# A change to a kernel

A Trainium2 kernel in Tile for eight cores. Each change is traced through the code before it is run; then its result is given, and at the end why.

## The inputs

From the reference program:

~~~python
D_MODEL = 1024
BATCH = 1
SEQ = 512
DEPTH = 2
N_A_LAYERS = DEPTH // 2
N_B_LAYERS = DEPTH - N_A_LAYERS
D_SSM = D_MODEL
SSM_GROUP = 16
N_GROUPS = D_SSM // SSM_GROUP
STATE = 64
N_HEADS = 16
HEAD_DIM = 64
D_ATT = N_HEADS * HEAD_DIM
D_FF = 2816
CONV_W = 3
Q_BLOCK = 128
EPS = 1e-6
DT_MIN = 1e-3
DT_MAX = 1e-1
kernel_name = "yoco_s5_stickbreaking_convffn"
_drawn_inputs = setup_float32
def setup_float32(seed: int = 0) -> dict:
    key = jax.random.key(0)
    ks = jax.random.split(key, 24)
    f32 = jnp.float32
    nrm = lambda k, shape, s: jax.random.normal(k, shape, f32) * s
    n_idx = jnp.arange(STATE, dtype=f32)
    return {
        "x": jax.random.normal(ks[0], (BATCH, SEQ, D_MODEL), f32),
        "norm_mix": 1.0 + nrm(ks[1], (DEPTH, D_MODEL), 0.02),
        "norm_ffn": 1.0 + nrm(ks[2], (DEPTH, D_MODEL), 0.02),
        "norm_kv": 1.0 + nrm(ks[3], (D_MODEL,), 0.02),
        "norm_final": 1.0 + nrm(ks[4], (D_MODEL,), 0.02),
        "ssm_w_in": nrm(ks[5], (N_A_LAYERS, D_MODEL, D_SSM), D_MODEL ** -0.5),
        "ssm_a_re": -0.5 * jnp.exp(nrm(ks[6], (N_A_LAYERS, N_GROUPS, STATE), 0.05)),
        "ssm_a_im": math.pi * n_idx + nrm(ks[7], (N_A_LAYERS, N_GROUPS, STATE), 0.01),
        "ssm_log_dt": jax.random.uniform(ks[8], (N_A_LAYERS, N_GROUPS), f32,
                                         minval=math.log(DT_MIN), maxval=math.log(DT_MAX)),
        "ssm_b_re": nrm(ks[9], (N_A_LAYERS, N_GROUPS, STATE, SSM_GROUP), (2 * SSM_GROUP) ** -0.5),
        "ssm_b_im": nrm(ks[10], (N_A_LAYERS, N_GROUPS, STATE, SSM_GROUP), (2 * SSM_GROUP) ** -0.5),
        "ssm_c_re": nrm(ks[11], (N_A_LAYERS, N_GROUPS, SSM_GROUP, STATE), (2 * STATE) ** -0.5),
        "ssm_c_im": nrm(ks[12], (N_A_LAYERS, N_GROUPS, SSM_GROUP, STATE), (2 * STATE) ** -0.5),
        "ssm_d": nrm(ks[13], (N_A_LAYERS, N_GROUPS, SSM_GROUP), 1.0),
        "ssm_w_glu": nrm(ks[14], (N_A_LAYERS, D_SSM, 2 * D_MODEL), D_SSM ** -0.5),
        "kv_w": nrm(ks[15], (D_MODEL, 2 * D_ATT), D_MODEL ** -0.5),
        "attn_w_q": nrm(ks[16], (N_B_LAYERS, D_MODEL, D_ATT), D_MODEL ** -0.5),
        "attn_w_o": nrm(ks[17], (N_B_LAYERS, D_ATT, D_MODEL), D_ATT ** -0.5),
        "ffn_w_up": nrm(ks[18], (DEPTH, D_MODEL, 2 * D_FF), D_MODEL ** -0.5),
        "ffn_conv_w": nrm(ks[19], (DEPTH, CONV_W, 1, D_FF), CONV_W ** -0.5),
        "ffn_conv_b": nrm(ks[20], (DEPTH, D_FF), 0.01),
        "ffn_w_down": nrm(ks[21], (DEPTH, D_FF, D_MODEL), D_FF ** -0.5),
    }
def setup_float32(seed=0):
    import zlib
    import numpy as np
    out = dict(_drawn_inputs(seed))
    spreads = {}
    factors = {'norm_mix': 5.397,
     'norm_ffn': 2.792,
     'norm_kv': 5.365,
     'norm_final': 2.871,
     'ssm_a_re': 8.0,
     'ssm_b_re': 3.203,
     'ssm_b_im': 3.168,
     'ssm_c_re': 3.215,
     'ssm_c_im': 3.161,
     'ffn_conv_b': 8.0}
    for name, (base, spread) in spreads.items():
        noise = np.random.default_rng([zlib.crc32(name.encode()), seed]).standard_normal(out[name].shape)
        drawn = base * np.exp(spread * noise) if base else spread * noise
        out[name] = __import__('jax').numpy.asarray(drawn.astype(out[name].dtype))
    for name, factor in factors.items():
        out[name] = (out[name] * factor).astype(out[name].dtype)
    return out
def setup_inputs():
    return {k: jnp.asarray(v).astype(jnp.bfloat16) for k, v in setup_float32(0).items()}
~~~

## The kernel

This version passes the check below. Parts that the changes do not touch are left out, as marked.

~~~python
import math
from contextlib import ExitStack
import numpy as np
import concourse.bass as bass
from concourse import mybir
G8 = [list(range(8))]
ACT = mybir.ActivationFunctionType
ALU = mybir.AluOpType
BF = mybir.dt.bfloat16
F32 = mybir.dt.float32
HF = mybir.dt.float16
AX8 = ("core_a", "core_b", "hbm")
TWO_PI = 6.2831845
MAGIC = 12582912.0
def input_shard_spec():
    return {
        "ssm_w_in": (None, None, AX8),
        "ssm_a_re": (None, AX8, None),
        "ssm_a_im": (None, AX8, None),
        "ssm_log_dt": (None, AX8),
        "ssm_b_re": (None, AX8, None, None),
        "ssm_b_im": (None, AX8, None, None),
        "ssm_c_re": (None, AX8, None, None),
        "ssm_c_im": (None, AX8, None, None),
        "ssm_d": (None, AX8, None),
        "attn_w_q": (None, None, AX8),
        "ffn_conv_w": (None, None, None, AX8),
        "ffn_conv_b": (None, AX8),
        "ffn_w_down": (None, AX8, None),
    }
def _consts():
    p = np.arange(128)
    ident = np.eye(128)
    bmask = (p[:, None] // 16 == p[None, :] // 16).astype(np.float32)
    tri = -(p[:, None] >= p[None, :]).astype(np.float32)
    ones = -np.ones((128, 128), np.float32)
    cm = (p[:, None] < p[None, :]).astype(np.float32)
    bm = np.where(cm > 0, 0.0, -60000.0)
    perm = np.zeros((128, 128))
    perm[p[:64] + 64, p[:64]] = 1
# ... lines 41 to 47 stand in the diff
    sgn = np.where(p < 64, 1.0, -1.0)[:, None]
# ... lines 49 to 55 stand in the diff
    out = outs[0]
    b16_np, f32_np = _consts()
    b16_d = nc.inline_tensor(b16_np, name="cst_b16")
    f32_d = nc.inline_tensor(f32_np, name="cst_f32")
    NF = f32_np.shape[1]
    pid = nc.sync.partition_id()
    with tc.sbuf_pool(name="sb", bufs=1) as sb:
        def T(shape, dt, name, tag=None, bufs=1):
            if tag is None:
                return sb.tile(shape, dt, name=name)
            return sb.tile(shape, dt, name=name, tag=tag, bufs=bufs)
        ET = mybir.EngineType
        cur = [None, None]
        stack = ExitStack()
        def scratch(name, engines=()):
            stack.close()
            if name:
                cur[0] = stack.enter_context(tc.sbuf_pool(name=name, bufs=1, reuse_waits="tile"))
                cur[1] = stack.enter_context(tc.psum_pool(name="p" + name, bufs=1, reuse_waits="tile"))
                stack.enter_context(tc.manual_schedule(engines=set(engines)))
        scratch("sc1", (ET.Pool, ET.SP, ET.PE, ET.DVE, ET.Activation))
        def S(shape, dt, name, tag=None, bufs=1):
            if tag is None:
                return cur[0].tile(shape, dt, name=name)
            return cur[0].tile(shape, dt, name=name, tag=tag, bufs=bufs)
        def PS(tag, shape=(128, 512), dt=F32, bufs=None):
            return cur[1].tile(list(shape), dt, name=tag, tag=tag, bufs=bufs or {"mm": 6, "acc": 2, "tr": 2, "b4": 1}[tag])
        V, A, P, TE, SY = nc.vector, nc.scalar, nc.gpsimd, nc.tensor, nc.sync
        cf = T([128, NF], F32, "cf")
        cb = T([128, 896], HF, "cb")
        x0 = T([64, 1024], BF, "x0")
        ldt = T([128, 8], BF, "ldt")
        rowsA, rowsN, rowsB = T([16, 128], BF, "rowsA"), T([16, 128], BF, "rowsN"), T([24, 128], BF, "rowsB")
        bst = T([128, 2, 8, 16], BF, "bst")
        cnat = T([128, 192], BF, "cnat")
        win = T([128, 8, 128], BF, "win")
        dcol = T([128, 1], BF, "dcol")
        crow = T([8, 352], BF, "crow")
        wglu = T([128, 8, 2048], BF, "wglu")
        xr = [T([128, 256], BF, f"xr{h}") for h in range(2)]
        wup = [T([128, 8, 2, 352], BF, f"wup{l}") for l in range(2)]
        wdn = [T([128, 3, 1024], BF, f"wdn{l}") for l in range(2)]
        wq = T([128, 8, 128], BF, "wq")
        wkv = T([128, 8, 2, 128], BF, "wkv")
        wo = T([128, 8, 1024], BF, "wo")
        gfin = T([128, 256], BF, "gfin")
        warm = T([128, 1], F32, "warm")
# ... lines 103 to 139 stand in the diff
            SY.dma_start(out=rowsB[16:24, :], in_=ins["norm_kv"].rearrange("(k c) -> k c", c=128))
# ... lines 141 to 152 stand in the diff
                    SY.dma_start(out=wup[l][:, k, 0, :], in_=src[:, k, bass.ds(pid * 352, 352)])
                    SY.dma_start(out=wup[l][:, k, 1, :], in_=src[:, k, bass.ds(pid * 352 + 2816, 352)])
                for i in range(3):
                    n = 128 if i < 2 else 96
                    for c in range(0, 1024, 512):
                        SY.dma_start(out=wdn[l][0:n, i, c:c + 512], in_=ins["ffn_w_down"][l, 128 * i:128 * i + n, c:c + 512])
            load_ffn(0)
            kvs = ins["kv_w"].rearrange("(k p) c -> p k c", p=128)
            qsrc = ins["attn_w_q"][0].rearrange("(k p) c -> p k c", p=128)
            for k in range(0, 8, 2):
                SY.dma_start(out=wq[:, k:k + 2, :], in_=qsrc[:, k:k + 2, :])
                SY.dma_start(out=wkv[:, k:k + 2, 0, :], in_=kvs[:, k:k + 2, bass.ds(pid * 128, 128)])
                SY.dma_start(out=wkv[:, k:k + 2, 1, :], in_=kvs[:, k:k + 2, bass.ds(pid * 128 + 1024, 128)])
            SY.dma_start(out=cb[:, 384:896], in_=b16_d[:, 384:896])
            for k in range(8):
                for c in range(0, 1024, 512):
                    SY.dma_start(out=wo[:, k, c:c + 512], in_=ins["attn_w_o"][0, 128 * k:128 * k + 128, c:c + 512])
            load_ffn(1)
            for j in range(4):
# ... lines 172 to 194 stand in the diff
                inc = cc.remote_dma_broadcast_einops(dst[:], src, remote_sem=cc.sems[0], repeat="R p f -> S p R f")
                cc.wait_inc(cc.sems[0], inc, acquire=[dst[:]])
            return dst
        def alltoall(src, shape, pattern, name, sizes=None, tag=None, stream=None):
            dst = S(shape, HF, name, tag, 2)
            with tc.collective(replica_groups=G8, shared_outs=[dst[:]], sems=1, stream=stream) as cc:
                inc = cc.remote_dma_broadcast_einops(dst[:], src, remote_sem=cc.sems[0], rearrange=pattern, sizes=sizes)
                cc.wait_inc(cc.sems[0], inc, acquire=[dst[:]])
            return dst
        R, RN = T([128, 16], F32, "R"), T([128, 16], F32, "RN")
        pt = PS("tr")
        TE.matmul(pt[:, 0:16], rowsA[:, :], ident[0:16, 0:16], start=True, stop=True)
        V.tensor_copy(R[:], pt[:, 0:16])
        are, aim = R[:, 0:8], R[:, 8:16]
        g_nm0, g_nm1 = RN[:, 0:8], RN[:, 8:16]
        R2 = T([128, 24], F32, "R2")
        g_nf0, g_nf1, g_kv = (R2[:, 8 * i:8 * i + 8] for i in range(3))
        g_nf = [g_nf0, g_nf1]
        cwt = T([128, 3, 8], F32, "cwt")
        def late_rows():
            pt = PS("tr")
            TE.matmul(pt[:, 0:24], rowsB[:, :], ident[0:24, 0:24], start=True, stop=True)
            V.tensor_copy(R2[:], pt[:, 0:24])
            pt = PS("tr")
            for i in range(3):
                n = 128 if i < 2 else 96
                TE.matmul(pt[0:n, 8 * i:8 * i + 8], crow[:, 128 * i:128 * i + n], ident[0:8, 0:8], start=True, stop=True, skip_group_check=True)
            V.tensor_copy(cwt[:, 0:2, :], pt[:, 0:16].rearrange("p (a b) -> p a b", a=2))
            V.tensor_copy(cwt[0:96, 2, :], pt[0:96, 16:24])
        def heat(n, tag="tr"):
            wt = PS(tag)
            for _ in range(n):
                TE.matmul(wt[:, 0:384], ident, cb[:, 0:384], start=True, stop=True)
        sq, f_, am, p1, p2 = (S([128, 2, 8], F32, n) for n in ("sq", "f", "am", "p1", "p2"))
        den = S([128, 8], F32, "den")
        araim = R[:, 0:16].rearrange("p (v g) -> p v g", v=2)
        V.tensor_tensor(sq[:], araim, araim, ALU.mult)
        V.tensor_tensor(den[:], sq[:, 0], sq[:, 1], ALU.add)
        V.reciprocal(den[:], den[:])
        dt_ = S([128, 8], F32, "dt_")
        A.activation(dt_[:], ldt[:], ACT.Exp)
        ar, th = S([128, 8], F32, "ar"), S([128, 8], F32, "th")
        V.scalar_tensor_tensor(th[:], aim, 1.0 / (2 * math.pi), dt_[:], op0=ALU.mult, op1=ALU.mult)
        V.tensor_tensor(ar[:], are, dt_[:], ALU.mult)
        shk, shc = [128, 9, 8], [128, 8, 64]
# ... lines 240 to 265 stand in the diff
            A.activation(cs[:, 1], ang[:], ACT.Sin, scale=TWO_PI)
            A.activation(ab[:], ang[:], ACT.Abs)
# ... lines 268 to 281 stand in the diff
        XYc = S([128, 2, 8, 16], HF, "XYc")
        A.activation(XYc[:, 0].rearrange("p g h -> p (g h)"), ptc[:, 0:128], ACT.Copy, scale=sgn)
# ... lines 284 to 294 stand in the diff
        V.tensor_tensor(p2[:], am[:], aim.unsqueeze(1).to_broadcast([128, 2, 8]), ALU.mult)
# ... lines 296 to 301 stand in the diff
            V.tensor_tensor(mt[:], bst[:], f_[:, v, :].unsqueeze(1).unsqueeze(3).to_broadcast([128, 2, 8, 16]), ALU.mult)
        V.tensor_tensor(XY[:, 0], m1[:, 0], m2[:, 1], ALU.add)
        V.tensor_tensor(XY[:, 1], m1[:, 1], m2[:, 0], ALU.subtract)
        def ks(a, k):
            return a.unsqueeze(1).to_broadcast([128, k, 8, 16])
        def kg(v, k):
            return ARh[:, v, 0:k, :].unsqueeze(3).to_broadcast([128, k, 8, 16])
# ... lines 309 to 354 stand in the diff
                j = half * 4 + jj
                for e in range(2):
                    TE.matmul(pk[:, jj * 128:jj * 128 + 128].rearrange("p (a e h) -> p a e h", e=2, h=16)[:, :, e, :],
                              XY[:, 0].rearrange("p g h -> p (g h)"),
# ... lines 359 to 365 stand in the diff
                TE.matmul(px[:, :, :, e, :], perm, CA[0][:, kk:kk + 3, :, 32 * e:32 * e + 16], start=(e == 0), stop=True, skip_group_check=True)
# ... lines 367 to 402 stand in the diff
            P.tensor_tensor(wks[:], wkv[:, :, 0, :], g_kv.unsqueeze(2).to_broadcast([128, 8, 128]), ALU.mult)
            P.tensor_tensor(wvs[:], wkv[:, :, 1, :], g_kv.unsqueeze(2).to_broadcast([128, 8, 128]), ALU.mult)
        def rowpack(lhs, w, base, pz, c0):
            for k in range(8):
                for j in range(4):
                    TE.matmul(pz[32 * j:32 * j + 32, c0:c0 + 256], lhs(k), w[:, k, base + 256 * j:base + 256 * j + 256],
                              start=(k == 0), stop=(k == 7), skip_group_check=True)
        gz, sqs, hbs, hv, rss = {}, {}, {}, {}, {}
# ... lines 411 to 417 stand in the diff
            A.activation(sg[:], z[:, 256:512], ACT.Tanh, scale=0.5)
            V.scalar_tensor_tensor(sg[:], sg[:], 1.0, z[:, 0:256], op0=ALU.add, op1=ALU.mult)
            x1 = T([128, 256], F32, f"x1{h}")
            V.scalar_tensor_tensor(x1[:], sg[:], 0.5, xr[h][:], op0=ALU.mult, op1=ALU.add)
            xs[h] = x1
        def nsq(h, name):
            junk = S([128, 256], HF, "junk" + name, "junk", 2)
            ss = T([128, 1], F32, "ss" + name)
            A.activation(junk[:], xs[h][:], ACT.Square, accum_out=ss[:])
            sqs[h] = ss
        def nsel(h, name):
            pt = PS("tr")
            TE.matmul(pt[:, 0:1], sel32, sqs[h][:], start=True, stop=True)
            nt = T([128, 2], F32, "nt" + name)
            V.tensor_scalar(nt[:, 0:1], pt[:, 0:1], 1.0 / 1024, 1e-6, op0=ALU.mult, op1=ALU.add)
            P.tensor_tensor(nt[:, 1:2], nt[:, 0:1], mhalf, ALU.pow)
            rss[h] = nt[:, 1:2]
        def nhb(h, name):
            hb = T([128, 256], HF, "hb" + name)
            V.tensor_scalar(hb[:], xs[h][:], rss[h], None, op0=ALU.mult)
            hbs[h] = hb
        def ngo(h, name, gain):
            pt = PS("tr", (128, 1024), HF)
            for b in range(2):
                TE.transpose(pt[:, 128 * b:128 * b + 128], hbs[h][:, 128 * b:128 * b + 128], ident)
            hT = T([128, 8, 32], HF, "hT" + name)
            o = hT[:].rearrange("p (j b) t -> p j b t", j=4)
            i = pt[:, 0:256].rearrange("p (b j t) -> p j b t", b=2, j=4)
            if gain is None:
                V.tensor_copy(o, i)
            else:
                V.tensor_tensor(o, i, gain.rearrange("p (j b) -> p j b", j=4).unsqueeze(3).to_broadcast([128, 4, 2, 32]), ALU.mult)
            g = allgather(hT[:].rearrange("p k t -> p (k t)"), "g" + name, 256, "gx", stream=h)
# ... lines 451 to 454 left out
        def upmm(l, h, i, v):
            n = 128 if i < 2 else 96
            gus[l, h, i, v] = PS("mm")
            for k in range(8):
                TE.matmul(gus[l, h, i, v][0:n, 0:256].rearrange("p (r t) -> p r t", r=8),
                          wup[l][:, k, v, 128 * i:128 * i + n], hv[h][:, :, k, :],
                          start=(k == 0), stop=(k == 7), skip_group_check=True)
        def upg(l, h, i):
# ... lines 463 to 469 left out
            A.copy(gs[0:n, 2:258], gus[l, h, i, 0][0:n, 0:256])
            gss[l, h, i] = gs
        def upc(l, h, i):
# ... lines 473 to 476 left out
            V.tensor_scalar(ac[0:n], gs[0:n, 2:258], c(2), cwt[0:n, i, 6 + l:7 + l], op0=ALU.mult, op1=ALU.add)
            V.scalar_tensor_tensor(ac[0:n], gs[0:n, 1:257], c(1), ac[0:n], op0=ALU.mult, op1=ALU.add)
            V.scalar_tensor_tensor(ac[0:n], gs[0:n, 0:256], c(0), ac[0:n], op0=ALU.mult, op1=ALU.add)
            A.activation(ac[0:n], ac[0:n], ACT.Silu)
            acs[l, h, i] = ac
        def upm(l, h, i):
            n = 128 if i < 2 else 96
            at = S([128, 256], HF, f"at{l}{h}{i}", "at", 6)
# ... lines 485 to 493 left out
        def down(l, h, c, own=None):
            if own is not None:
                part = own[:].rearrange("p (j a) c -> p j a c", a=2)
            else:
                if c == 0:
                    parts[l, h] = S([128, 4, 2, 256], HF, f"part{l}{h}", "part", 2)
                part = parts[l, h][:, 2 * c:2 * c + 2]
            for a in range(2):
                pd = PS("mm")
                for i in range(3):
                    n = 128 if i < 2 else 96
                    TE.matmul(pd[:], acts[l, h, i][0:n, 128 * a:128 * a + 128],
                              wdn[l][0:n, i, 512 * c:512 * c + 512], start=(i == 0), stop=(i == 2))
                eng = V.tensor_copy if a else A.copy
                eng(part[:, :, a, :], pd[:].rearrange("p (j c) -> p j c", j=2))
        def send(l, h):
            rvs[l, h] = alltoall(parts[l, h][:].rearrange("p j a c -> p (j a c)"), [128, 8, 256], "R (S t) (q c) -> S (q t) R c",
                                 f"rv{l}{h}", sizes={"q": 8, "t": 16}, tag="rv", stream=h)
        def summ(l, h, q0=0, q1=128):
            if q0 == 0:
                sms[h] = PS("mm")
            sm = sms[h]
            for r in range(8):
                TE.matmul(sm[q0:q1, 0:256], ident[q0:q1, q0:q1], rvs[l, h][q0:q1, r, :], start=(r == 0), stop=(r == 7), skip_group_check=True)
# ... lines 518 to 520 left out
            V.tensor_tensor(xn[:], sm[:, 0:256], xs[h][:], ALU.add)
            xs[h] = xn
        kT = T([128, 512], HF, "kT")
        vv = T([128, 4, 128], HF, "vv")
        qTs, zs, Ls, vTs, ops, obs = {}, {}, {}, {}, {}, {}
        def proj(h, w, pz, c0):
            for k in range(8):
                TE.matmul(pz[:, c0:c0 + 256].rearrange("p (r t) -> p r t", r=8), w[:, k, :], hv[h][:, :, k, :],
                          start=(k == 0), stop=(k == 7), skip_group_check=True)
        def qproj(h):
            qp = PS("mm")
            proj(h, wqs, qp, 0)
            qTs[h] = T([128, 256], HF, f"qT{h}")
            A.mul(qTs[h][:], qp[:, 0:256], 0.125)
        def kproj(h):
            kp = PS("mm")
            proj(h, wks, kp, 0)
            V.tensor_copy(kT[:, 256 * h:256 * h + 256], kp[:, 0:256])
        def vproj(h):
            vp = PS("mm")
            proj(h, wvs, vp, 0)
            vTs[h] = T([128, 256], HF, f"vT{h}")
            A.copy(vTs[h][:], vp[:, 0:256])
        def vtr(h):
            pt = PS("tr", (128, 1024), HF)
            for a in range(2):
                TE.transpose(pt[:, 128 * a:128 * a + 128], vTs[h][:, 128 * a:128 * a + 128], ident)
            V.tensor_copy(vv[:, 2 * h:2 * h + 2, :], pt[:, 0:256].rearrange("p (a c) -> p a c", a=2))
        def diag2(ap):
            return ap.rearrange("p (b c) -> p b c", c=128)[:, 0::2, :]
        def score(h, n, q):
            z = PS("mm")
# ... lines 553 to 558 left out
            TE.matmul(z[:, 0:256], kk[:, s0:s0 + 128], qq, start=True, stop=True, skip_group_check=True)
            TE.matmul(z[:, 256:wd], kk[:, s0 + 128:s0 + 256], qq[:, 128:256] if dg else qq, start=False, stop=True, skip_group_check=True)
            nm = f"{h}{n}{q}"
            L = S([128, 512], HF, "L" + nm, "L", 6)
            A.activation(L[:, 0:wd], z[:, 0:wd], ACT.Softplus)
            Ls[h, n, q] = L
        def maskL(h, n):
            L = Ls[h, n, h]
            if True:
                V.scalar_tensor_tensor(diag2(L[:, 0:384]), diag2(L[:, 0:384]), 60000.0, cmask.unsqueeze(1).to_broadcast([128, 2, 128]), op0=ALU.min, op1=ALU.mult)
        def weigh(h, n, q):
# ... lines 570 to 572 left out
            def acc(o, w, r):
                TE.matmul(o, w, r, start=False, stop=True, skip_group_check=True)
            if dg:
                acc(diag2(z[:, 0:384]), ident, bneg.unsqueeze(1).to_broadcast([128, 2, 128]))
            acc(z[:, 0:wd], tri, L[:, 0:wd])
            if dg:
                acc(z[:, 128:256], mones, L[:, 256:384])
            else:
                acc(z[:, 0:256], mones, L[:, 256:512])
                L1 = Ls[h, n, 1]
                acc(z[:].rearrange("p (e t) -> p e t", e=2), mones, L1[:, 0:256].unsqueeze(1).to_broadcast([128, 2, 256]))
                acc(z[:].rearrange("p (e t) -> p e t", e=2)[:, :, 128:256], mones, L1[:, 256:384].unsqueeze(1).to_broadcast([128, 2, 128]))
            w = S([128, 512], HF, f"w{h}{n}{q}", "w", 4)
            A.activation(w[:, 0:wd], z[:, 0:wd], ACT.Exp)
            return w
        def apply(h, n, q, w, first, last):
            if (h, 0) not in ops:
                ops[h, 0] = PS("tr")
            o = ops[h, 0][64 * n:64 * n + 64, :]
            vn = vv[:, :, 64 * n:64 * n + 64]
            TE.matmul(o[:, 0:256], vn[:, 2 * q, :], w[:, 0:256], start=first, stop=False, skip_group_check=True)
            if q == h:
                TE.matmul(o[:, 128:256], vn[:, 2 * q + 1, :], w[:, 256:384], start=False, stop=last, skip_group_check=True)
# ... lines 596 to 723 left out
        with tc.collective(replica_groups=G8, shared_outs=[dst[:]], sems=2, stream=1) as cc:
            for c in range(2):
                down(1, 1, c, pt2[c])
                inc = cc.remote_dma_broadcast_einops(dst[64 * c:64 * c + 64], pt2[c][:].rearrange("p j c -> p (j c)"), remote_sem=cc.sems[c],
                                                     rearrange="R (S t) (q c) -> S (q t) R c", sizes={"q": 4, "t": 16})
            for c in range(2):
                cc.wait_inc(cc.sems[c], inc, acquire=[dst[64 * c:64 * c + 64]])
# ... lines 731 to 737 left out
~~~

## The check

Each version is built for the chip and then run in the instruction-level simulator with its race detector on. The run must end, and the outputs must be finite and agree with the reference within bounds. A version can fail by a data race, a semaphore race, a deadlock, NaN or inf, wrong values, a read of memory that it has not written, or a refusal by the build. The simulator fills memory that was never written with NaN and refuses most reads of bytes that still belong to an earlier tile. Tile gives a tile its slot at its first write; tiles of one tag take their slots in the order in which the code first writes them, while other ready work may be reordered; a deadlock over slots is found when the kernel is built.

## Change 1, to the kernel above

~~~diff
--- before.py
+++ after.py
@@ -41,7 +41,6 @@
     perm[p[:64], p[:64] + 64] = -1
     b16 = np.concatenate([ident, bmask, perm, tri, ones, cm, bm], 1)
     b16 = b16.astype(np.float16)
-    sel64 = (p[:, None] % 64 == p[None, :] % 64).astype(np.float32)
     sel32 = (p[:, None] % 32 == p[None, :] % 32).astype(np.float32)
     kv = np.tile(np.arange(9)[None, :], (128, 1))
     cv = np.tile((8 * np.arange(64))[None, :], (128, 1))
@@ -49,7 +48,7 @@
     even = ((p // 16) % 2 == 0).astype(np.float32)[:, None]
     hpi = np.full((128, 1), math.pi / 2)
     mhalf = np.full((128, 1), -0.5)
-    f32 = np.concatenate([sel64, sel32, kv, cv, sgn, -sgn, even, 1 - even, -even, even - 1, hpi, mhalf], 1)
+    f32 = np.concatenate([kv, cv, sgn, -sgn, even, 1 - even, hpi, mhalf, sel32], 1)
     return b16, f32.astype(np.float32)
 def kernel(tc, ins, outs):
     nc = tc.nc
@@ -103,37 +102,36 @@
         V.memset(warm[:], 0.0)
         CA = [S([128, 9, 4, 48], HF, f"CA{i}") for i in range(2)]
         mm_ = [S([128, 8, 64], HF, f"m{i}") for i in range(2)]
-        rho = S([128, 8, 64], F32, "rho")
+        rho = S([128, 8, 32], F32, "rho")
         V.memset(rho[:, :, 0:1], 0.0)
         for i in range(2):
             V.memset(CA[i][:, :, :, 16:32], 0.0)
             V.memset(mm_[i][:, :, 0:1], 0.0)
+        A.dma_start(out=rowsA[0:8, :], in_=ins["ssm_a_re"][0].unsqueeze(1).to_broadcast([8, 2, 64]))
+        A.dma_start(out=rowsA[8:16, :], in_=ins["ssm_a_im"][0].unsqueeze(1).to_broadcast([8, 2, 64]))
         A.activation(warm[:], warm[:], ACT.Exp)
+        P.dma_start(out=cb[:, 0:384], in_=b16_d[:, 0:384])
+        P.dma_start(out=ldt[:], in_=ins["ssm_log_dt"][:, :].to_broadcast([128, 8]))
         for h in range(2):
             SY.dma_start(out=x0[32 * h:32 * h + 32, :], in_=ins["x"][0, bass.ds(pid * 32 + 256 * h, 32), :])
-        A.dma_start(out=cb[:, 0:384], in_=b16_d[:, 0:384])
-        A.dma_start(out=rowsA[0:8, :], in_=ins["ssm_a_re"][0].unsqueeze(1).to_broadcast([8, 2, 64]))
-        A.dma_start(out=rowsA[8:16, :], in_=ins["ssm_a_im"][0].unsqueeze(1).to_broadcast([8, 2, 64]))
-        A.dma_start(out=rowsN[:], in_=ins["norm_mix"].rearrange("l (k c) -> (l k) c", c=128))
-        P.dma_start(out=ldt[:], in_=ins["ssm_log_dt"][:, :].to_broadcast([128, 8]))
-        SY.dma_start(out=cf[:], in_=f32_d[:, :])
+        P.dma_start(out=cf[:, 0:79], in_=f32_d[:, 0:79])
+        P.dma_start(out=rowsN[:], in_=ins["norm_mix"].rearrange("l (k c) -> (l k) c", c=128))
         bre = ins["ssm_b_re"][0].rearrange("g p h -> p g h")
         bim = ins["ssm_b_im"][0].rearrange("g p h -> p g h")
         P.dma_start(out=cnat[:, 0:64], in_=ins["ssm_c_re"][0].rearrange("g h p -> (g h) p"))
         P.dma_start(out=cnat[:, 64:128], in_=ins["ssm_c_im"][0].rearrange("g h p -> (g h) p"))
-        P.dma_start(out=bst[0:64, 0], in_=bre)
-        P.dma_start(out=bst[64:128, 0], in_=bim)
-        P.dma_start(out=bst[0:64, 1], in_=bim)
-        P.dma_start(out=bst[64:128, 1], in_=bre)
-        SY.dma_start(out=dcol[:], in_=ins["ssm_d"][0].rearrange("g h -> (g h)").unsqueeze(1))
+        SY.dma_start(out=bst[0:64, 0], in_=bre)
+        SY.dma_start(out=bst[64:128, 0], in_=bim)
+        SY.dma_start(out=bst[0:64, 1], in_=bim)
+        SY.dma_start(out=bst[64:128, 1], in_=bre)
         wsrc = ins["ssm_w_in"][0].rearrange("(k p) c -> p k c", p=128)
         for k in range(0, 8, 4):
             SY.dma_start(out=win[:, k:k + 4, :], in_=wsrc[:, k:k + 4, :])
+        SY.dma_start(out=dcol[:], in_=ins["ssm_d"][0].rearrange("g h -> (g h)").unsqueeze(1))
         def load_glu(k, c, n):
             return SY.dma_start(out=wglu[:, k, c:c + n], in_=ins["ssm_w_glu"][0, 128 * k:128 * k + 128, c:c + n])
         for k in range(2):
-            for c in range(0, 2048, 1024):
-                load_glu(k, c, 1024)
+            load_glu(k, 0, 1024)
         def load_rest(gate):
             d = SY.dma_start(out=rowsB[0:16, :], in_=ins["norm_ffn"].rearrange("l (k c) -> (l k) c", c=128))
             tc.add_manual_dep(d.ins, gate, mybir.DependencyInfo(mybir.DependencyClass.Sync, mybir.DependencyReason.DATA), reason="after the first gather")
@@ -141,12 +139,17 @@
             SY.dma_start(out=crow[0:6, :], in_=ins["ffn_conv_w"].rearrange("l t o c -> (l t o) c"))
             SY.dma_start(out=crow[6:8, :], in_=ins["ffn_conv_b"][:, :])
             for k in range(2, 8):
-                for c, n in ((0, 704), (704, 672), (1376, 672)):
-                    load_glu(k, c, n)
-            for h in range(2):
-                for j in range(4):
-                    SY.dma_start(out=xr[h][32 * j:32 * j + 32, :],
-                                 in_=ins["x"][0, bass.ds(pid * 32 + 256 * h, 32), 256 * j:256 * j + 256])
+                load_glu(k, 0, 512)
+                load_glu(k, 512, 512)
+            for k in range(8):
+                load_glu(k, 1024, 512)
+                load_glu(k, 1536, 512)
+                if k == 3:
+                    SY.dma_start(out=cf[:, 79:207], in_=f32_d[:, 79:207])
+                    for h in range(2):
+                        for j in range(4):
+                            SY.dma_start(out=xr[h][32 * j:32 * j + 32, :],
+                                         in_=ins["x"][0, bass.ds(pid * 32 + 256 * h, 32), 256 * j:256 * j + 256])
             def load_ffn(l):
                 src = ins["ffn_w_up"][l].rearrange("(k p) c -> p k c", p=128)
                 for k in range(8):
@@ -172,23 +175,8 @@
                 SY.dma_start(out=gfin[32 * j:32 * j + 32, :],
                              in_=ins["norm_final"][256 * j:256 * j + 256].unsqueeze(0).to_broadcast([32, 256]))
         ident, bmask, perm, tri, mones, cmask, bneg = (cb[:, 128 * i:128 * i + 128] for i in range(7))
-        sel64, sel32 = cf[:, 0:128], cf[:, 128:256]
-        kvec, cvec = cf[:, 256:265], cf[:, 265:329]
-        sgn, nsgn, mev, mod_, nmev, nmod, hpi, mhalf = (cf[:, 329 + i:330 + i] for i in range(8))
-        def rstd_of(x_ap, sel, tagn):
-            n = x_ap.shape[0]
-            junk = T([128, x_ap.shape[-1]], HF, "junk" + tagn, f"junk{x_ap.shape[-1]}", 2)
-            ss = T([128, 1], F32, "ss" + tagn)
-            A.activation(junk[0:n], x_ap, ACT.Square, accum_out=ss[0:n])
-            src = ss[0:n]
-            if sel is not None:
-                pt = PS("tr")
-                TE.matmul(pt[:, 0:1], sel, ss[:], start=True, stop=True)
-                src = pt[:, 0:1]
-            nt = T([128, 2], F32, "nt" + tagn)
-            V.tensor_scalar(nt[0:n, 0:1], src, 1.0 / 1024, 1e-6, op0=ALU.mult, op1=ALU.add)
-            P.tensor_tensor(nt[0:n, 1:2], nt[0:n, 0:1], mhalf[0:n], ALU.pow)
-            return nt[0:n, 1:2]
+        kvec, cvec, sel32 = cf[:, 0:9], cf[:, 9:73], cf[:, 79:207]
+        sgn, nsgn, mev, mod_, hpi, mhalf = (cf[:, 73 + i:74 + i] for i in range(6))
         def allgather(src, name, n, tag=None, dt=HF, stream=None):
             dst = S([128, 8, n], dt, name, tag, 3)
             with tc.collective(replica_groups=G8, shared_outs=[dst[:]], sems=1, stream=stream) as cc:
@@ -240,26 +228,17 @@
         angk, rdk, mag = (S(shk, F32, n) for n in ("angk", "rdk", "mag"))
         angc, rdc = S(shc, F32, "angc"), S(shc, F32, "rdc")
         kb = kvec.unsqueeze(2).to_broadcast(shk)
+        V.tensor_tensor(mag[:], ar[:].unsqueeze(1).to_broadcast(shk), kb, ALU.mult)
+        A.activation(mag[:], mag[:], ACT.Exp)
         V.tensor_tensor(angk[:], th[:].unsqueeze(1).to_broadcast(shk), kb, ALU.mult)
-        V.tensor_tensor(mag[:], ar[:].unsqueeze(1).to_broadcast(shk), kb, ALU.mult)
         V.tensor_scalar(rdk[:], angk[:], MAGIC, MAGIC, op0=ALU.add, op1=ALU.subtract)
         V.tensor_tensor(angk[:], angk[:], rdk[:], ALU.subtract)
-        rs0 = rstd_of(x0[:], None, "x0")
-        A.activation(mag[:], mag[:], ACT.Exp)
-        V.tensor_tensor(angc[:], th[:].unsqueeze(2).to_broadcast(shc), cvec.unsqueeze(1).to_broadcast(shc), ALU.mult)
-        V.tensor_scalar(rdc[:], angc[:], MAGIC, MAGIC, op0=ALU.add, op1=ALU.subtract)
-        V.tensor_tensor(angc[:], angc[:], rdc[:], ALU.subtract)
-        V.tensor_copy(cnat[:, 128:192], cnat[:, 0:64])
-        dcf = S([128, 1], F32, "dcf")
-        pt = PS("tr")
-        TE.matmul(pt[:, 0:16], rowsN[:, :], ident[0:16, 0:16], start=True, stop=True)
-        V.tensor_copy(RN[:], pt[:, 0:16])
-        V.tensor_scalar(bst[:, 1], bst[:, 1], nsgn, None, op0=ALU.mult)
-        h0 = T([64, 1024], HF, "h0")
-        V.tensor_scalar(h0[:], x0[:], rs0, None, op0=ALU.mult)
-        pt = PS("tr", (128, 1024), HF)
-        for b in range(8):
-            TE.transpose(pt[:, 64 * b:64 * b + 64], h0[:, 128 * b:128 * b + 128], ident[0:64, 0:64])
+        ss0, jk0 = S([64, 4], F32, "ss0"), S([64, 1024], F32, "jk0")
+        A.activation(jk0[:, 0:512], x0[:, 0:512], ACT.Square, accum_out=ss0[:, 0:1])
+        V.tensor_tensor_reduce(jk0[:, 512:1024], x0[:, 512:1024], x0[:, 512:1024], 1.0, 1024e-6, ALU.mult, ALU.add, ss0[:, 1:2])
+        V.tensor_scalar(ss0[:, 2:3], ss0[:, 0:1], ss0[:, 1:2], 1.0 / 1024, op0=ALU.add, op1=ALU.mult)
+        P.tensor_tensor(ss0[:, 3:4], ss0[:, 2:3], mhalf[0:64], ALU.pow)
+        rs0 = ss0[:, 3:4]
         def cos_sin(ang, shape, name):
             cs = S([shape[0], 2] + shape[1:], F32, "cs" + name)
             ab = S(shape, F32, "ab" + name)
@@ -268,14 +247,31 @@
             A.activation(cs[:, 0], ab[:], ACT.Sin, scale=-TWO_PI, bias=hpi)
             return cs
         csk = cos_sin(angk, shk, "k")
-        h0T = T([128, 8, 64], HF, "h0T")
-        gate = V.tensor_tensor(h0T[:], pt[:, 0:512].rearrange("p (b t) -> p b t", b=8),
-                               g_nm0.unsqueeze(2).to_broadcast([128, 8, 64]), ALU.mult)
-        h0g = allgather(h0T[:].rearrange("p k t -> p (k t)"), "h0g", 512)
-        load_rest(gate.ins.name)
+        V.tensor_tensor(angc[:], th[:].unsqueeze(2).to_broadcast(shc), cvec.unsqueeze(1).to_broadcast(shc), ALU.mult)
+        h0 = T([64, 1024], HF, "h0")
+        V.tensor_scalar(h0[:], x0[:], rs0, None, op0=ALU.mult)
+        pt = PS("tr", (128, 1024), HF)
+        for h in range(2):
+            for b in range(8):
+                TE.transpose(pt[:, 256 * h + 32 * b:256 * h + 32 * b + 32], h0[32 * h:32 * h + 32, 128 * b:128 * b + 128], ident[32 * h:32 * h + 32, 32 * h:32 * h + 32])
+        prn = PS("acc")
+        TE.matmul(prn[:, 0:16], rowsN[:, :], ident[0:16, 0:16], start=True, stop=True)
+        V.tensor_copy(RN[:], prn[:, 0:16])
+        V.tensor_copy(cnat[:, 128:192], cnat[:, 0:64])
         ptc = PS("tr")
         for v in range(2):
             TE.matmul(ptc[:, 128 * v:128 * v + 128], cnat[:, 64 * v:64 * v + 128], ident, start=True, stop=True, skip_group_check=True)
+        h0T = [T([128, 8, 32], HF, f"h0T{h}") for h in range(2)]
+        h0g = [S([128, 8, 256], HF, f"h0g{h}") for h in range(2)]
+        for h in range(2):
+            gate = V.tensor_tensor(h0T[h][:], pt[:, 256 * h:256 * h + 256].rearrange("p (b t) -> p b t", b=8),
+                                   g_nm0.unsqueeze(2).to_broadcast([128, 8, 32]), ALU.mult)
+        with tc.collective(replica_groups=G8, shared_outs=[h0g[0][:], h0g[1][:]], sems=2) as cc:
+            incs = [cc.remote_dma_broadcast_einops(h0g[h][:], h0T[h][:].rearrange("p k t -> p (k t)"), remote_sem=cc.sems[h],
+                                                   repeat="R p f -> S p R f") for h in range(2)]
+            for h in range(2):
+                cc.wait_inc(cc.sems[h], incs[h], acquire=[h0g[h][:]])
+        load_rest(gate.ins.name)
         ARI, ARh, ARx = S([128, 2, 9, 8], F32, "ARI"), S([128, 2, 9, 8], HF, "ARh"), S([128, 2, 8, 8, 16], HF, "ARx")
         V.tensor_tensor(ARI[:], csk[:], mag[:].unsqueeze(1).to_broadcast([128, 2, 9, 8]), ALU.mult)
         V.tensor_copy(ARh[:], ARI[:])
@@ -284,11 +280,6 @@
         A.mul(XYc[:, 1].rearrange("p g h -> p (g h)"), ptc[:, 128:256], -1.0)
         for v in range(2):
             A.copy(ARx[:, v], ARI[:, v, 0:8, :].unsqueeze(3).to_broadcast([128, 8, 8, 16]))
-        csc = cos_sin(angc, shc, "c")
-        cosT, sinT = csc[:, 0], csc[:, 1]
-        gl = T([128, 1], F32, "gl")
-        A.activation(gl[:], warm[:], ACT.Gelu_apprx_tanh)
-        P.tensor_copy(rho[:, :, 1:64], mag[:, 8, :].unsqueeze(2).to_broadcast([128, 8, 63]))
         V.tensor_scalar(am[:, 0], ARI[:, 0, 1, :], 1.0, None, op0=ALU.subtract)
         V.tensor_copy(am[:, 1], ARI[:, 1, 1, :])
         V.tensor_tensor(p1[:], am[:], are.unsqueeze(1).to_broadcast([128, 2, 8]), ALU.mult)
@@ -296,6 +287,7 @@
         V.tensor_tensor(f_[:, 0], p1[:, 0], p2[:, 1], ALU.add)
         V.tensor_tensor(f_[:, 1], p1[:, 1], p2[:, 0], ALU.subtract)
         V.tensor_tensor(f_[:], f_[:], den[:].unsqueeze(1).to_broadcast([128, 2, 8]), ALU.mult)
+        V.tensor_scalar(bst[:, 1], bst[:, 1], nsgn, None, op0=ALU.mult)
         m1, m2 = (S([128, 2, 8, 16], F32, f"bm{i}") for i in range(2))
         XY = S([128, 2, 8, 16], HF, "XY")
         for mt, v in ((m1, 0), (m2, 1)):
@@ -309,46 +301,56 @@
         c1, c2 = S([128, 9, 8, 16], HF, "c1"), S([128, 9, 8, 16], HF, "c2")
         P.tensor_tensor(c1[:], ks(XYc[:, 0], 9), kg(0, 9), ALU.mult)
         P.tensor_tensor(c2[:], ks(XYc[:, 1], 9), kg(1, 9), ALU.mult)
+        P.tensor_copy(rho[:, :, 1:32], mag[:, 8, :].unsqueeze(2).to_broadcast([128, 8, 31]))
+        V.tensor_scalar(rdc[:], angc[:], MAGIC, MAGIC, op0=ALU.add, op1=ALU.subtract)
+        V.tensor_tensor(angc[:], angc[:], rdc[:], ALU.subtract)
+        csc = cos_sin(angc, shc, "c")
+        cosT, sinT = csc[:, 0], csc[:, 1]
         q1, q2, AB = (S([128, 8, 8, 16], HF, n) for n in ("q1", "q2", "AB"))
         V.tensor_tensor(q1[:], ks(XY[:, 0], 8), ARx[:, 0], ALU.mult)
         V.tensor_tensor(q2[:], ks(XY[:, 1], 8), ARx[:, 1], ALU.mult)
         V.tensor_tensor(AB[:], q1[:], q2[:], ALU.add)
+        heat(9)
+        us = S([128, 8, 64], HF, "us")
+        use = [S([128, 8, 64], HF, f"use{e}") for e in range(2)]
+        upp = [None, None]
+        def umm(h):
+            upp[h] = PS("acc")
+            h0v = h0g[h][:].rearrange("p r (k t) -> p k r t", k=8)
+            for k in range(8):
+                TE.matmul(upp[h][:, 0:256].rearrange("p (r t) -> p r t", r=8), win[:, k, :], h0v[:, k], start=(k == 0), stop=(k == 7), skip_group_check=True)
+        def uev(h):
+            src = upp[h][:, 0:256].rearrange("p (c r) -> p r c", r=8)
+            A.activation(use[0][:, :, 32 * h:32 * h + 32], src, ACT.Copy, scale=mev)
+            V.tensor_scalar(use[1][:, :, 32 * h:32 * h + 32], src, mod_, None, op0=ALU.mult)
+            A.copy(us[:, :, 32 * h:32 * h + 32], src)
+        W = S([128, 8, 192], HF, "W")
+        pB = PS("b4", (128, 4, 512))
+        def bmm(h):
+            for v in range(2):
+                for e in range(2):
+                    for r in range(8):
+                        for gp in range(4):
+                            o = pB[:, gp, 256 * h:256 * h + 128].rearrange("p (e v c) -> p e v c", e=2, v=2)[:, e, v, :]
+                            TE.matmul(o, W[32 * gp:32 * gp + 32, 7 - r, 64 * v:64 * v + 128], use[e][32 * gp:32 * gp + 32, r, 32 * h:32 * h + 32],
+                                      start=(r == 0), stop=(r == 7), skip_group_check=True)
+        umm(0)
+        ptw = [PS("tr", (128, 4, 128), HF) for _ in range(2)]
+        for k in range(8):
+            TE.transpose(ptw[k // 4][:, k % 4, :], AB[:, k].rearrange("p g h -> p (g h)"), ident)
+        A.copy(W[:, 0:4, 0:128], ptw[0][:])
+        V.tensor_copy(W[:, 4:8, 0:128], ptw[1][:])
+        uev(0)
+        V.tensor_scalar(W[:, :, 128:192], W[:, :, 0:64], -1.0, None, op0=ALU.mult)
+        gl = T([128, 1], F32, "gl")
+        A.activation(gl[:], warm[:], ACT.Gelu_apprx_tanh)
+        bmm(0)
         for e in range(2):
             V.tensor_tensor(CA[0][:, :, :, 32 * e:32 * e + 16],
                             c1[:].rearrange("p k (a e) h -> p k a e h", e=2)[:, :, :, e, :],
                             c2[:].rearrange("p k (a e) h -> p k a e h", e=2)[:, :, :, e, :], ALU.add)
+        umm(1)
         Kr, Kj = S([128, 8, 128], HF, "Kr"), S([128, 9, 128], HF, "Kj")
-        heat(11)
-        upp = PS("acc")
-        h0v = h0g[:].rearrange("p r (k h t) -> p k h r t", k=8, h=2)
-        def umm(k):
-            TE.matmul(upp[:].rearrange("p (h r t) -> p h r t", h=2, r=8), win[:, k, :], h0v[:, k], start=(k == 0), stop=(k == 7), skip_group_check=True)
-        for k in range(4):
-            umm(k)
-        ptw = [PS("tr", (128, 4, 128), HF) for _ in range(2)]
-        for k in range(8):
-            TE.transpose(ptw[k // 4][:, k % 4, :], AB[:, k].rearrange("p g h -> p (g h)"), ident)
-        for k in range(4, 8):
-            umm(k)
-        us = S([128, 8, 64], HF, "us")
-        W = [S([128, 8, 192], HF, f"W{i}") for i in range(2)]
-        A.activation(W[0][:, 0:4, 0:128], ptw[0][:], ACT.Copy, scale=mev)
-        A.copy(us[:], upp[:].rearrange("p (c r) -> p r c", r=8))
-        V.tensor_scalar(W[1][:, 4:8, 0:128], ptw[1][:], mod_, None, op0=ALU.mult)
-        V.tensor_scalar(W[0][:, 4:8, 0:128], ptw[1][:], mev, None, op0=ALU.mult)
-        V.tensor_scalar(W[1][:, 0:4, 0:128], ptw[0][:], mod_, None, op0=ALU.mult)
-        for w in W:
-            V.tensor_scalar(w[:, :, 128:192], w[:, :, 0:64], -1.0, None, op0=ALU.mult)
-        pB = PS("b4", (128, 4, 512))
-        for v in range(2):
-            for e in range(2):
-                for r in range(8):
-                    for gp in range(4):
-                        o = pB[:, gp, 0:256].rearrange("p (e v c) -> p e v c", e=2, v=2)[:, e, v, :]
-                        TE.matmul(o, W[e][32 * gp:32 * gp + 32, 7 - r, 64 * v:64 * v + 128], us[32 * gp:32 * gp + 32, r, :],
-                                  start=(r == 0), stop=(r == 7), skip_group_check=True)
-        V.tensor_copy(dcf[:], dcol[:])
-        V.tensor_scalar(Kj[:, 8, :], ident, dcf[:], None, op0=ALU.mult)
         for half in range(2):
             pk = PS("tr")
             for jj in range(4):
@@ -359,7 +361,24 @@
                               CA[0][:, j, :, 32 * e:32 * e + 16], start=(jj == 0 and e == 0), stop=True, skip_group_check=True)
             A.copy(Kr[:, half * 4:half * 4 + 4, :], pk[:].rearrange("p (j c) -> p j c", j=4))
             if half == 0:
-                P.tensor_tensor(Kj[:, half * 4:half * 4 + 4, :], Kr[:, half * 4:half * 4 + 4, :], bmask.unsqueeze(1).to_broadcast([128, 4, 128]), ALU.mult)
+                P.tensor_tensor(Kj[:, 0:4, :], Kr[:, 0:4, :], bmask.unsqueeze(1).to_broadcast([128, 4, 128]), ALU.mult)
+        Bt, Bu, St = ([S([128, 8, 32], F32, f"{n}{h}") for h in range(2)] for n in ("Bt", "Bu", "St"))
+        cr = S([128, 8], F32, "cr")
+        def rot(h):
+            c = slice(32 * h, 32 * h + 32)
+            pv = pB[:, :, 256 * h:256 * h + 128].rearrange("p g (e v c) -> p v g e c", e=2, v=2)
+            for t, v, tb in ((Bt, 0, cosT), (Bu, 1, sinT)):
+                V.tensor_tensor(t[h][:].rearrange("p (g e) c -> p g e c", e=2), pv[:, v], tb[:, :, c].rearrange("p (g e) c -> p g e c", e=2), ALU.mult)
+            V.tensor_tensor(Bt[h][:], Bt[h][:], Bu[h][:], ALU.add)
+        def scan(h):
+            if h:
+                V.tensor_tensor(cr[:], St[0][:, :, 31], mag[:, 8, :], ALU.mult)
+                V.tensor_tensor(Bt[1][:, :, 0], Bt[1][:, :, 0], cr[:], ALU.add)
+            V.tensor_tensor_scan(St[h][:].rearrange("p g c -> p (g c)"), rho[:].rearrange("p g c -> p (g c)"),
+                                 Bt[h][:].rearrange("p g c -> p (g c)"), 0.0, ALU.mult, ALU.add)
+            n = 32 if h == 0 else 31
+            for i, tb in enumerate((cosT, sinT)):
+                V.tensor_tensor(mm_[i][:, :, 32 * h + 1:32 * h + 1 + n], tb[:, :, 32 * h:32 * h + n], St[h][:, :, 0:n], ALU.mult)
         for kk in range(0, 9, 3):
             px = PS("tr", (128, 3, 4, 2, 16))
             for e in range(2):
@@ -367,36 +386,36 @@
             o = CA[1][:, kk:kk + 3, :, :]
             for e in range(2):
                 A.copy(o[:, :, :, 32 * e:32 * e + 16], px[:, :, :, e, :])
-        Bt = S([128, 8, 64], F32, "Bt")
-        Bu = S([128, 8, 64], F32, "Bu")
-        pv = pB[:, :, 0:256].rearrange("p g (e v c) -> p v g e c", e=2, v=2)
-        for t, v, tb in ((Bt, 0, cosT), (Bu, 1, sinT)):
-            V.tensor_tensor(t[:].rearrange("p (g e) c -> p g e c", e=2), pv[:, v], tb.rearrange("p (g e) c -> p g e c", e=2), ALU.mult)
+        rot(0)
+        dcf = S([128, 1], F32, "dcf")
+        V.tensor_copy(dcf[:], dcol[:])
+        V.tensor_scalar(Kj[:, 8, :], ident, dcf[:], None, op0=ALU.mult)
         V.tensor_tensor(Kj[:, 4:8, :], Kr[:, 4:8, :], bmask.unsqueeze(1).to_broadcast([128, 4, 128]), ALU.mult)
-        V.tensor_tensor(Bt[:], Bt[:], Bu[:], ALU.add)
-        St = S([128, 8, 64], F32, "St")
-        V.tensor_tensor_scan(St[:].rearrange("p g c -> p (g c)"), rho[:].rearrange("p g c -> p (g c)"),
-                             Bt[:].rearrange("p g c -> p (g c)"), 0.0, ALU.mult, ALU.add)
-        for i, tb in enumerate((cosT, sinT)):
-            V.tensor_tensor(mm_[i][:, :, 1:64], tb[:, :, 0:63], St[:, :, 0:63], ALU.mult)
-        heat(6)
-        yp = PS("acc")
-        ypv = yp[:].rearrange("p (r c) -> p r c", r=8)
-        TE.matmul(ypv[:], Kj[:, 8, :], us[:], start=True, stop=False, skip_group_check=True)
-        for j in range(8):
-            TE.matmul(ypv[:, j:8, :], Kj[:, j, :], us[:, 0:8 - j, :], start=False, stop=False, skip_group_check=True)
-        for i in range(2):
-            for r in range(8):
-                for e in range(2):
-                    for gp in range(4):
-                        TE.matmul(ypv[32 * gp:32 * gp + 32, r, :], CA[i][:, r + 1, gp, 16 * e:16 * e + 32],
-                                  mm_[i][:, 2 * gp + e, :], start=False, stop=(i == 1 and e == 1), skip_group_check=True)
-        ysb = T([128, 8, 2, 4, 8], HF, "ysb")
+        scan(0)
+        uev(1)
+        bmm(1)
+        rot(1)
+        scan(1)
+        yg, ysb = [T([128, 8, 32], HF, f"yg{h}") for h in range(2)], [T([128, 8, 4, 8], HF, f"ysb{h}") for h in range(2)]
         for h in range(2):
-            A.activation(ysb[:, :, h], yp[:].rearrange("p (r h s c) -> p h s c r", r=8, h=2, s=8)[:, h], ACT.Gelu_apprx_tanh)
+            yp = PS("acc")
+            ypv = yp[:, 0:256].rearrange("p (r c) -> p r c", r=8)
+            c = slice(32 * h, 32 * h + 32)
+            TE.matmul(ypv[:], Kj[:, 8, :], us[:, :, c], start=True, stop=False, skip_group_check=True)
+            for j in range(8):
+                TE.matmul(ypv[:, j:8, :], Kj[:, j, :], us[:, 0:8 - j, c], start=False, stop=False, skip_group_check=True)
+            for i in range(2):
+                for r in range(8):
+                    for e in range(2):
+                        for gp in range(4):
+                            TE.matmul(ypv[32 * gp:32 * gp + 32, r, :], CA[i][:, r + 1, gp, 16 * e:16 * e + 32],
+                                      mm_[i][:, 2 * gp + e, c], start=False, stop=(i == 1 and e == 1), skip_group_check=True)
+            A.activation(ysb[h][:], yp[:, 0:256].rearrange("p (r s c) -> p s c r", r=8, s=8), ACT.Gelu_apprx_tanh)
+            with tc.collective(replica_groups=G8, shared_outs=[yg[h][:]], sems=1, stream=h) as cc:
+                inc = cc.remote_dma_broadcast_einops(yg[h][:], ysb[h][:].rearrange("p s c r -> p s (c r)"), remote_sem=cc.sems[0], rearrange="R p S f -> S p R f")
+                cc.wait_inc(cc.sems[0], inc, acquire=[yg[h][:]])
         scratch("sc2", (ET.Pool, ET.SP, ET.PE, ET.DVE, ET.Activation))
         xs = [None, None]
-        yg = alltoall(ysb[:].rearrange("p s h c r -> p s (h c r)"), [128, 8, 64], "R p S f -> S p R f", "yg")
         wqs, wks, wvs = (T([128, 8, 128], HF, n) for n in ("wqs", "wks", "wvs"))
         def fold():
             P.tensor_tensor(wqs[:], wq[:], g_nm1.unsqueeze(2).to_broadcast([128, 8, 128]), ALU.mult)
@@ -411,7 +430,7 @@
         def glu(h):
             gz[h] = PS("mm")
             for v in range(2):
-                rowpack(lambda k: yg[:, k, 32 * h:32 * h + 32], wglu, 1024 * v, gz[h], 256 * v)
+                rowpack(lambda k: yg[h][:, k, :], wglu, 1024 * v, gz[h], 256 * v)
         def glu2(h):
             z = gz[h]
             sg = T([128, 256], F32, f"sg{h}")
~~~

### Trace

1. The hunks, in order.
- Constants: `sel64`, `-even` and `even - 1` go; columns become kv, cv, sgn, -sgn, even, 1-even, hpi, mhalf, sel32.
- Loads: `rho` shrinks to 32 columns, DMAs change queue, and `cf` is loaded in two parts.
- `load_rest`: new `wglu` pieces; `cf[:, 79:207]` and `xr` go in at k == 3.
- Views: new `cf` slices; `rstd_of` is removed.
- First norm: `ss0`, `jk0`, `tensor_tensor_reduce`.
- Transposes of `h0` become 32-row blocks into one `pt`; `prn` goes on tag "acc"; there are two `h0g` tiles and two semaphores.
- `bst` sign, `rho` copy and `csc` move later.
- `W` becomes one tile, with masks moved to `use[e]`; `umm`, `uev`, `bmm`, `rot`, `scan` run per half.
- Output: two `yp`, two `ysb`, two `yg`, each with its own collective; `glu` reads `yg[h]`.

2. Constants. Widths 9 + 64 + 6 give 79, and `sel32` takes 79:207. `kvec` 0:9, `cvec` 9:73 and six columns from 73 match, with `mhalf` at 78. Is `sel32` loaded before `nsel`? `SY.dma_start(out=cf[:, 79:207], ...)` writes it in `load_rest`, ahead of that read in program order, and Tile makes the read wait. This closes.

3. Weights. Rows k = 0, 1 get columns 0:1024 early; k = 2..7 get 0:512 and 512:1024; all eight get 1024:1536 and 1536:2048. Every `wglu` byte has a writer. The `xr` loads still cover four 32-row blocks per half.

4. First norm. ScalarE sums 512 squares into `ss0[:, 0:1]`. VectorE writes the other sum, with 1024e-6 folded in, to `ss0[:, 1:2]`. The next line gives (sum + 1024e-6)/1024, which is mean + 1e-6. GpSimd then raises it to -0.5 with all operands in SBUF. The argument order of `tensor_tensor_reduce` is not shown by any other line; read in the natural way, the arithmetic is right.

5. Transposes. The new lines are
`for h in range(2):` / `for b in range(8):` / `TE.transpose(pt[:, 256 * h + 32 * b:...], h0[32 * h:32 * h + 32, 128 * b:...], ident[32 * h:32 * h + 32, 32 * h:32 * h + 32])`.
First trip: h = 0, b = 0, rows 0..31 to fp16 columns 0:32. Trip h = 0, b = 7 goes to 224:256. Trip h = 1, b = 0 takes rows 32..63 to 256:288, and the last trip goes to 480:512. Values are right: each is an identity block, each run is 32 elements (even) and starts on a 4-byte boundary.

6. Which bank do they write? `pt` is (128, 1024) in fp16, 2048 bytes, so one bank; all sixteen outputs are in it on all four quadrants. Which rows of the array? The first eight have operands starting at partition 0 with K = 32, and the next eight at partition 32. The Trainium skill's tensor engine page says the row tile follows the operands' start partition, and that matmuls in distinct row groups run concurrently, about 4 ns apart. So (h = 0, b = 7) and (h = 1, b = 0) are two TensorE writes from different row tiles into one bank and the same quadrants.

7. Does anything order the pair? Both are on PE and no instruction lies between them. Tile gives two TensorE instructions on one bank queue order only, which does not cover row tiles. The Trainium skill's PSUM page states that different row tiles may not access one PSUM bank at the same time, and that two TensorE writes from different row tiles of one tiling mode into one bank × quadrant raise `PSUM_COLLISION` (at four or more fp32 columns, with silently wrong sums at one or two). The older line used `h0[:, ...]` with `ident[0:64, 0:64]`, one 64-row tile for all eight blocks, so it had no such pair. Disjoint columns do not help, because the rule goes by bank and quadrant. This suspicion stays open as a bank conflict.

8. Is the same shape elsewhere? `bmm` uses row tiles 32·gp, but writes `pB[:, gp, ...]`, one bank per gp in a (128, 4, 512) fp32 tile. Row tiles there never share a bank. `umm`, the K matmuls and `px` use K = 128. The `ypv` writes at 32·gp differ by column tile with K = 128, which is allowed. The `h0` transposes alone break the pattern.

9. PSUM slots. "tr" 2 + "acc" 2 + "b4" 4 make eight banks. "acc" order is `prn`, `upp[0]`, `upp[1]`, `yp` 0, `yp` 1. `upp[1]` takes `prn`'s slot, released by the `RN` copy; `yp` 0 needs `uev(0)` and `yp` 1 needs `uev(1)`, both earlier. "tr" order is R, `pt`, `ptc`, heat, two `ptw`, two `pk`, three `px`; each predecessor's last reader precedes the writer in program order. There is no slot cycle.

10. `bmm` accumulation. For fixed (v, e, gp), r runs 0..7, and the next group in that bank starts after r = 7. A start clears only bits, so finished sums stay. `bmm(1)` writes columns 256:384 while `rot(0)` reads 0:128 of the same banks on VectorE; Tile serializes that two-engine pair. The masks moved from `W` to `use[e]` act on the same contracted partition, so the product is unchanged.

11. Halves. `upp` holds 32·rank + t, so time = 8c + r with c in 0..31, matching "p (c r) -> p r c". `mm_` column 0 is memset; `scan(0)` writes 1:33 and `scan(1)` writes 33:64. The carry `cr = St[0][:, :, 31] * mag[:, 8, :]` is added to column 0 of `Bt[1]`, while `rho` column 0 is zero, so the recurrence joins correctly. `yp` 0 reads `mm_` 0:32, all written.

12. Moved producers. `RN` is copied from `prn` before the gain product; `cnat[:, 128:192]` is copied before `ptc`; `bst[:, 1]` is multiplied by `nsgn` before `m1`; `angc` is reduced before `csc`. Each read has its writer first.

13. Collectives. `h0g` uses one semaphore per half, each waited with its own increment. `yg[h]` is [128, 8, 32], from `ysb[h]` arranged (s)(c r) with 4·8 = 32 tokens. All four tiles are in the lasting pool, so closing `sc1` does not end their life. No wait has two sources.

14. Finding. Arithmetic, slots, loads and semaphores close. The fault met first is the adjacent pair of transposes from row tiles 0 and 32 into one bank, early in the kernel, before any output. Whether the simulator times the two as overlapping decides it, and by the stated concurrency they do. The forecast is a PSUM bank conflict; the remaining doubt is whether the check models row-tile overlap for transposes.

Verdict before the run: it fails with a data race (chance of passing: 36 in 100).

### Result

The version failed with a data race.

~~~text
concourse.bass_interp.WorkerRaceCondition: Worker process crashed during simulation: 1 (exit code 1), 2 (exit code 1), 3 (exit code 1), 4 (exit code 1), 5 (exit code 1), 6 (exit code 1), 7 (exit code 1), 8 (exit code 1)
Worker 1 raised bass_rust.PsumBankConflict: PSUM bank conflict (core 0): PE WRITE(tr_208) and the earlier PE WRITE(tr_208) both use PSUM bank 1, partitions 0-31, and nothing orders them: the earlier instruction is PE instruction #18 and engine PE is only synchronized with PE instructions through #2. PSUM collision: two Tensor Engine matmuls from different row tiles (stationary operands at SBUF partitions 0 and 32, tiling mode 32x128) write the same PSUM bank quadrant (partitions 0-127 and 0-127) without ordering. The PE array runs different row tiles of one tiling mode concurrently; on trn2 th [cut]
Prior Instruction I-216 :  PE Matmult out=[dt.float16@tr_208_set+224:[[1024, 128], [1, 32]]] in=[dt.float16@cb_108_set:[[896, 32], [1, 32]], dt.float16@h0_206_set+896:[[1024, 32], [1, 128]]] start_tensor_calc=True stop_tensor_calc=True is_transpose=True tile_size=(32, 128) tile_position=(0, 0) ldweights=False  layer=timed_kernel
Current Instruction I-217 :  PE Matmult out=[dt.float16@tr_208_set+256:[[1024, 128], [1, 32]]] in=[dt.float16@cb_108_set+28704:[[896, 32], [1, 32]], dt.float16@h0_206_set+32768:[[1024, 32], [1, 128]]] start_tensor_calc=True stop_tensor_calc=True is_transpose=True tile_size=(32, 128) tile_position=(32, 0) ldweights=False  layer=timed_kernel
Prior Instruction Traceback:
File "kernel.py", line 256, in kernel
TE.transpose(pt[:, 256 * h + 32 * b:256 * h + 32 * b + 32], h0[32 * h:32 * h + 32, 128 * b:128 * b + 128], ident[32 * h:32 * h + 32, 32 * h:32 * h + 32])
~~~

## Trying a fix

Steps 5 to 7 found this pair: I-216 is (h = 0, b = 7), ending at `tr_208` column 255 from row tile 0, and I-217 is (h = 1, b = 0), starting at 256 from row tile 32. One 64-row tile per block, as before the change, leaves no pair.

~~~diff
--- before.py
+++ after.py
@@ -252,7 +252,6 @@
         V.tensor_scalar(h0[:], x0[:], rs0, None, op0=ALU.mult)
         pt = PS("tr", (128, 1024), HF)
-        for h in range(2):
-            for b in range(8):
-                TE.transpose(pt[:, 256 * h + 32 * b:256 * h + 32 * b + 32], h0[32 * h:32 * h + 32, 128 * b:128 * b + 128], ident[32 * h:32 * h + 32, 32 * h:32 * h + 32])
+        for b in range(8):
+            TE.transpose(pt[:, 64 * b:64 * b + 64], h0[:, 128 * b:128 * b + 128], ident[0:64, 0:64])
         prn = PS("acc")
         TE.matmul(prn[:, 0:16], rowsN[:, :], ident[0:16, 0:16], start=True, stop=True)
@@ -265,5 +264,5 @@
         h0g = [S([128, 8, 256], HF, f"h0g{h}") for h in range(2)]
         for h in range(2):
-            gate = V.tensor_tensor(h0T[h][:], pt[:, 256 * h:256 * h + 256].rearrange("p (b t) -> p b t", b=8),
+            gate = V.tensor_tensor(h0T[h][:], pt[:, 0:512].rearrange("p (b h t) -> p h b t", b=8, h=2)[:, h],
                                    g_nm0.unsqueeze(2).to_broadcast([128, 8, 32]), ALU.mult)
         with tc.collective(replica_groups=G8, shared_outs=[h0g[0][:], h0g[1][:]], sems=2) as cc:
~~~

All eight transposes now start at partition 0, so one row tile writes the bank. Block b holds 64 columns, 32 per half, and the read picks columns 64b + 32h onward, so `h0T[h]` keeps its order. No tile or slot is added. The remaining risk is a later fault hidden by this early stop: the new collectives, the argument order of `tensor_tensor_reduce`, or the split scan. Each was recounted without finding one. Chance of passing: 72 in 100.

The patched version passed the check.

The run confirms that with one row tile writing the bank the check passes, so the new collectives, `tensor_tensor_reduce` and the split scan hold there too; the patched version was not run on a chip. The patch cures the fault and adds no wait. It gives up only the transposes by half, with each half's contiguous columns in `pt`; both gathers stay. The printed code shows no other place to mend.

## Why change 1 failed

The rule comes from the Trainium skill's PSUM page: two TensorE writes from different row tiles of one tiling mode may not meet in one PSUM bank and quadrant without ordering. Queue order does not supply that ordering: both transposes of the reported pair are in the PE queue, and the report says that nothing orders them. Before the change, the operands of all eight transposes started at partition 0, so a single row tile wrote the bank.

A chip is likely to be harmed too: the PSUM page records the collision error for matmul writes of this kind at four or more fp32 columns, and silently wrong sums at one or two. That measurement names no transposes.

The trace in hindsight. The forecast was right, and steps 5 to 7 decided it. The doubt in step 14, "whether the check models row-tile overlap for transposes", is settled: it does. The same step lets the outcome turn on whether the simulator times the two as overlapping; the report rests instead on the lack of any order between them. Step 4 read the argument order of `tensor_tensor_reduce` in the natural way; the patched version keeps that line and its outputs agree with the reference. Step 8's `bmm`, with row tiles 32·gp in separate banks, also stands there without a report. Step 13 says that all four tiles are in the lasting pool, but the two `h0g` tiles are made with `S`, so they belong to the scratch pool `sc1`; their readers, the `umm` matmuls, come before it closes. Its last sentence, that no wait has two sources, holds only in the sense that no two of these four broadcasts share a semaphore: each wait counts the increments of all eight senders.

To carry over. When a transpose or matmul is split by operand partitions, check whether the pieces start at different row tiles of one tiling mode and still write the same quadrant of one PSUM bank; queue order on TensorE does not separate them.
